# A change to a kernel

A Trainium2 kernel in raw Bass. Each change is traced through the code before it is run; then its result is given, and at the end why.

## The inputs

From the reference program:

~~~python
D_MODEL = 1024
BATCH = 1
SEQ = 1024
DEPTH = 2
DEC_BATCH = 1
DEC_SEQ = 32
PAST_LEN = 512
CHUNK = 64
Q_BLOCK = 128
D_HEAD = 64
H_A = (D_MODEL // 2) // D_HEAD
B_WIDTH = D_MODEL // 2
G_B = 4
B_CHUNK = 128
H_C = (D_MODEL // 2) // D_HEAD
KV_C = max(1, H_C // 4)
H_IDX = 4
D_IDX = 64
TOPK_MAX = 256
D_D = D_MODEL // 2
CONV_W = 3
D_FF = 4 * D_MODEL
N_EVEN = (DEPTH + 1) // 2
N_ODD = DEPTH // 2
EPS = 1e-6
NEG = -1e30
EVEN_SPLITS = (H_A * D_HEAD, H_A * D_HEAD, H_A * D_HEAD, B_WIDTH, B_WIDTH)
ODD_SPLITS = (H_C * D_HEAD, KV_C * D_HEAD, KV_C * D_HEAD, H_IDX * D_IDX, D_IDX, H_IDX, D_D, D_D, D_D)
EVEN_IN = sum(EVEN_SPLITS)
ODD_IN = sum(ODD_SPLITS)
MIX_OUT = H_A * D_HEAD + B_WIDTH
kernel_name = 'hybrid_streaming_encoder_step'
_drawn_inputs = setup_inputs
def setup_inputs(seed: int = 0) -> dict:
    key = jax.random.key(seed)
    ks = iter(jax.random.split(key, 32))
    def nrm(shape, scale=1.0):
        return jax.random.normal(next(ks), shape, jnp.float32) * scale
    def gain(shape):
        return 1.0 + 0.05 * nrm(shape)
    return {
        'x_prompt': nrm((BATCH, SEQ, D_MODEL)),
        'x_sample': nrm((DEC_BATCH, DEC_SEQ, D_MODEL)),
        'cache_a_k': nrm((N_EVEN, DEC_BATCH, PAST_LEN, H_A, D_HEAD)),
        'cache_a_v': nrm((N_EVEN, DEC_BATCH, PAST_LEN, H_A, D_HEAD)),
        'cache_c_k': nrm((N_ODD, DEC_BATCH, PAST_LEN, KV_C, D_HEAD)),
        'cache_c_v': nrm((N_ODD, DEC_BATCH, PAST_LEN, KV_C, D_HEAD)),
        'cache_c_kidx': nrm((N_ODD, DEC_BATCH, PAST_LEN, D_IDX)),
        'state_d_conv': nrm((N_ODD, DEC_BATCH, CONV_W - 1, D_D)),
        'norm_mix_g': gain((DEPTH, D_MODEL)),
        'norm_ffn_g': gain((DEPTH, D_MODEL)),
        'w_in_even': nrm((N_EVEN, D_MODEL, EVEN_IN), D_MODEL ** -0.5),
        'gq_a': gain((N_EVEN, D_HEAD)),
        'gk_a': gain((N_EVEN, D_HEAD)),
        'g_b': gain((N_EVEN, B_WIDTH)),
        'ws_b': nrm((N_EVEN, G_B, B_CHUNK, B_CHUNK), B_CHUNK ** -0.5),
        'bs_b': gain((N_EVEN, G_B, B_CHUNK)),
        'w_out_even': nrm((N_EVEN, MIX_OUT, D_MODEL), MIX_OUT ** -0.5),
        'w_in_odd': nrm((N_ODD, D_MODEL, ODD_IN), D_MODEL ** -0.5),
        'gq_c': gain((N_ODD, D_HEAD)),
        'gk_c': gain((N_ODD, D_HEAD)),
        'conv_w_d': nrm((N_ODD, CONV_W, D_D), CONV_W ** -0.5),
        'w_out_odd': nrm((N_ODD, MIX_OUT, D_MODEL), MIX_OUT ** -0.5),
        'w_ffn1': nrm((DEPTH, D_MODEL, D_FF), D_MODEL ** -0.5),
        'w_ffn2': nrm((DEPTH, D_FF, D_MODEL), D_FF ** -0.5),
    }
def setup_inputs(seed=0):
    import zlib
    import numpy as np
    out = dict(_drawn_inputs(seed))
    spreads = {}
    factors = {'gq_a': 4.208, 'gq_c': 8.0}
    for name, (base, spread) in spreads.items():
        noise = np.random.default_rng([zlib.crc32(name.encode()), seed]).standard_normal(out[name].shape)
        drawn = base * np.exp(spread * noise) if base else spread * noise
        out[name] = __import__('jax').numpy.asarray(drawn.astype(out[name].dtype))
    for name, factor in factors.items():
        out[name] = (out[name] * factor).astype(out[name].dtype)
    return out
~~~

## The kernel

This version passes the check below. Parts that the changes do not touch are left out, as marked.

~~~python
from contextlib import ExitStack
import concourse.bass as bass
from concourse import mybir
F32 = mybir.dt.float32
F32R = mybir.dt.float32r
BF16 = mybir.dt.bfloat16
I32 = mybir.dt.int32
ALU = mybir.AluOpType
ACT = mybir.ActivationFunctionType
P = 128
D = 1024
KT = D // P
TP, TS = 1024, 32
NT = TP + TS
NTT = 9
NCH, CH = 3, NT // 3
FF = 4096
PAST = 512
PT = PAST // P
HD = 64
NH = 8
EPS = 1e-6
NEG = -1e30
SC_UP = 2.0 ** 24
BIG = 2.0 ** 100
QC = 512
UN = 2048
EQ, EK, EV, EU, EVB = 0, 4, 8, 12, 16
OQ, OK, OV, OKI, OB, OC, OH = 0, 4, 5, 8, 9, 13, 17
NZ = 21
ODD_UNITS = [(896, 196), (768, 128), (0, 256), (256, 256), (512, 256),
             (1604, 256), (1860, 256), (2116, 256), (2372, 256), (1092, 256), (1348, 256)]
U_EIN, U_EOUT, U_F0, U_OIN, U_OOUT, U_F1 = 0, 10, 14, 46, 57, 61
J_N0 = 0
J_EIN = 1
E_UNITS = [0, 2, 4, 7, 9, 11, 13, 16, 22, 25]
E_COLS = [2048, 2304, 1536, 1792, 0, 256, 512, 768, 1024, 1280]
E_SVB, E_SQ, E_RQ, E_SK, E_RK = 6, 15, 18, 24, 27
J_EOUT = J_EIN + 31
J_F0 = J_EOUT + 8
J_OI = J_F0 + 160
J_OIN = J_OI + 3
J_OS = J_OIN + 10
J_OR = J_OIN + 15
J_OOUT = J_OIN + 24
J_F1 = J_OOUT + 8
NCHUNK = FF // 256
TOPK = 256
TOPK_S = (PAST + TS) // 4
SCORE0 = [0, 0, 0] + [sum(P * (b + 1) for b in range(2, n)) for n in range(3, 9)]
SC_S = sum(P * (b + 1) for b in range(2, 8))
def tok(i):
    return i * P, (P if i < 8 else TS)
def build_encoder(nc, dram):
    ctx = ExitStack()
    with ctx:
        base = (nc.sbuf_base + 31) // 32 * 32
        def at(name, offset, shape, dtype=F32):
            return nc.alloc_sbuf_tensor_at(name, shape, dtype, offset=base + offset)
        def sem(name):
            return ctx.enter_context(nc.semaphore(name))
        ZB = NT * 4
        o_z = 0
        o_h = o_z + NZ * ZB
        o_w = o_h + 2 * KT * ZB
        o_e = o_w + 6 * UN * 4
        o_f = o_e + (SC_S + PAST + TS) * 4
        Z = at("Z", o_z, [P, NZ, NT])
        xT = at("xT", o_z, [P, KT, NT])
        hid = at("hid", o_h + 4 * ZB, [P, 2, 2, 2, NT], F32R)
        rbuf = at("rbuf", o_h + 12 * ZB, [P, 2, NT])
        hz = at("hz", o_z + KT * ZB, [P, 6, 2, NT], F32R)
        sqt = at("sqt", o_z + 20 * ZB, [P, NT])
        h = at("h", o_h, [P, KT, 2, NT], F32R)
        stage = at("stage", o_w, [P, 2, UN])
        w_sp = at("w_sp", o_w + 2 * UN * 4, [P, 2, 2, UN], F32R)
# ... lines 77 to 88 left out
        G_MIX, G_FFN, G_QA, G_KA, G_VB, G_QC, G_KC, G_CW = 0, 16, 32, 33, 34, 38, 39, 40
# ... lines 90 to 110 left out
        PS = ctx.enter_context(nc.psum_tensor("PS", [P, 8, 512], F32))
        def psz(j):
            s = 3 * (j % 2)
            return PS[:, s:s + 3, 0:CH]
        def tri3(a):
            return a.rearrange("p (c n) -> p c n", c=NCH)
        spill = nc.dram_tensor("x_spill", [P, KT * NT], F32).ap()
        w_stage = [sem("w_stage0"), sem("w_stage1")]
        w_hi_done = sem("w_hi_done")
        w_split = sem("w_split")
        job_done = sem("job_done")
        set_free = [sem("set_free0"), sem("set_free1")]
# ... lines 123 to 150 left out
            def __init__(self, eng, s):
                self.eng, self.s, self.n, self.loop = eng, s, 0, 0
            def link(self, ins):
                self.mark(ins)
                self.sync()
            def mark(self, ins):
                self.n += 1
                ins.then_inc(self.s, 1)
            def sync(self):
                self.eng.wait_ge(self.s, self.n + self.loop)
            def begin(self, i, per):
                self.loop, self.first, self.per = i * per, self.n, per
            def end(self, times):
                assert self.n == self.first + self.per
                self.n, self.loop = self.first + self.per * times, 0
        def evacuated(eng, j, dj2=0):
            eng.wait_ge(set_free[j % 2], j // 2 + 1 + dj2)
        def out_start(eng, dst, src, **kw):
            eng.dma_start(dst, src, **kw).then_inc(out_dma, 16)
            outs[0] += 1
        def tile_ready(eng, blk, k):
            eng.wait_ge(h_ready, 8 * blk + k + 1)
        def gemm_tile(pe, j, slot, nk, wcol, wstep, m, rhs, dj2=0, blk=None, between=None, at_k=5, ks=range(KT)):
            if j >= 2:
                pe.wait_ge(set_free[j % 2], j // 2 + dj2)
            out = psz(j)
            for i, k in enumerate(ks[:nk]):
                if between is not None and i == at_k:
                    between()
                if blk is not None:
                    tile_ready(pe, blk, i)
                for n, (a, b) in enumerate(((0, 0), (0, 1), (1, 0))):
                    lhs = w_sp[:, slot, a, k * wstep + wcol:k * wstep + wcol + m]
                    for c in range(NCH):
                        mm = pe.matmul(out[0:m, c, :], lhs, rhs(k, b)[:, c * CH:(c + 1) * CH],
                                       start=(i == 0 and n == 0), stop=(i == nk - 1 and n == 2))
            mm.then_inc(job_done, 1)
        def ffn_h(k, b):
            return hz[:, k, b, :] if k < 6 else h[:, k - 6, b, :]
        def gemm_in_unit(pe, u, j, widths=(P, P), du=0, dj2=0, blk=None, rhs=lambda k, b: h[:, k, b, :]):
            pe.wait_ge(w_split, u + 1 + du)
            for t, m in enumerate(widths):
                gemm_tile(pe, j + t, u % 2, KT, t * P, 256, m, rhs, dj2,
                          blk if t == 0 else None)
        def pe_ffn(pe, u0, j0, blkh, c0, times):
            pe.wait_ge(w_split, u0 + 1)
            gemm_tile(pe, j0, u0 % 2, KT, 0, 256, P, ffn_h, blk=blkh)
            pe.wait_ge(ss_add, 7 * times)
            for b in range(2):
# ... lines 200 to 202 left out
            pe.matmul(PS[:, 6, 0:TS], ones[:, :], rstd[:, TP:NT], start=True, stop=True).then_inc(ss_done, 1)
            gemm_tile(pe, j0 + 1, u0 % 2, KT, P, 256, P, ffn_h)
            def chunk(c, first_up=True, du=0, dj2=0, dh=0):
                u, j = u0 + 2 * c + 1, j0 + 2 + 10 * c
                if first_up:
                    gemm_in_unit(pe, u, j, du=du, dj2=dj2, rhs=ffn_h)
                    u, j = u + 1, j + 2
                pe.wait_ge(w_split, u + 1 + du)
                pe.wait_ge(hid_ready, c0 + 2 * c + 2 + dh)
                for m in range(KT):
                    gemm_tile(pe, j + m, u % 2, 2, m * P, D, P, lambda k, b: hid[:, c % 2, k, b, :], dj2)
            with pe.Fori(0, 7) as i:
                for c in range(2):
# ... lines 216 to 223 left out
            def up(c, dj2=0, dt=0):
                j = j0 if c == 0 else j0 + 2 + 10 * (c - 1)
                for t in range(2):
                    n = c0 + 2 * c + t
                    evacuated(act, j + t, dj2)
                    x = rbuf[:, t, :]
                    act.activation(x, x, ACT.Square).then_inc(s_done, 1)
                    act.wait_ge(s_done, n + 1 + dt)
                    act.activation(hid[:, c % 2, t, 0, :], x, ACT.Copy).then_inc(hhi_done, 1)
# ... lines 233 to 237 left out
        def dve_ffn(dve, ch, j0, c0, times, last=True):
            dve.wait_ge(rt_done, 3 * times)
            ch.link(dve.reciprocal(rstd[:, :], rstd[:, :]))
            def low(c, t, dt=0):
                dve.wait_ge(hhi_done, c0 + 2 * c + t + 1 + dt)
                dve.tensor_tensor(hid[:, c % 2, t, 1, :], rbuf[:, t, :], hid[:, c % 2, t, 0, :].bitcast(F32),
                                  ALU.subtract).then_inc(hid_ready, 1)
            def up(c, dj2=0, dj=0, dt=0, last=True):
                j = j0 if c == 0 else j0 + 2 + 10 * (c - 1)
                for t in range(2):
                    dve.wait_ge(job_done, j + t + 1 + dj)
                    dve.scalar_tensor_tensor(tri3(rbuf[:, t, :]), psz(j + t), 0.0, tri3(rstd[:, :]), ALU.max,
                                             ALU.mult).then_inc(set_free[(j + t) % 2], 1)
                    if t == 0 or last:
                        low(c, t, dt)
            def down(c, dj2=0, dj=0, dt=0, low_of=None):
                j = j0 + 2 + 10 * c + (2 if c < 15 else 0)
                for m in range(KT):
                    dve.wait_ge(job_done, j + m + 1 + dj)
                    dve.tensor_tensor(tri3(xT[:, m, :]), psz(j + m), tri3(xT[:, m, :]),
                                      ALU.add).then_inc(set_free[(j + m) % 2], 1)
                    if m == 0 and low_of is not None:
                        low(low_of, 1, dt)
# ... lines 261 to 269 left out
        def x_tile_ready(eng, n, m):
            if n == 0:
                eng.wait_ge(xT_ready, NTT)
            else:
                evacuated(eng, {1: J_EOUT, 2: J_F0 + 152, 3: J_OOUT, 4: J_F1 + 152}[n] + m)
        NBLK = [0, 2, 3, 5]
        GAIN = [G_MIX, G_FFN, G_MIX + 8, G_FFN + 8]
        def act_pre_ffn(act, n):
            for k in range(KT):
                x_tile_ready(act, n, k)
                if k == 0:
# ... lines 281 to 289 left out
        def dve_pre_ffn(dve, n, j0):
            dve.wait_ge(x_back, 16 * (n // 2 + 1))
            for k in range(KT):
                dve.wait_ge(job_done, j0 + k + 1)
                dve.tensor_tensor(tri3(xT[:, k, :]), psz(j0 + k), tri3(xT[:, k, :]),
# ... lines 295 to 307 left out
        def act_x_sums(act):
# ... lines 309 to 316 left out
            act.wait_ge(vmix, 16)
            for k in range(KT):
                act.activation(h[:, k, 0, :], xT[:, k, :], ACT.Copy, scale=gv[:, G_MIX + k:G_MIX + k + 1]).then_inc(hi_done, 1)
                if k == 3:
# ... lines 321 to 325 left out
        def dve_x_lo(dve, ch):
            for k in range(KT):
                dve.wait_ge(hi_done, k + 1)
                dve.scalar_tensor_tensor(h[:, k, 1, :], xT[:, k, :], gv[:, G_MIX + k:G_MIX + k + 1],
                                         h[:, k, 0, :].bitcast(F32), ALU.mult, ALU.subtract).then_inc(h_ready, 1)
                if k == 4:
                    dve_x_diag(dve, ch)
        def dve_x_diag(dve, ch):
            dve.wait_ge(xss_done, NTT + 1)
            ch.link(dve.reciprocal(xss[:, 0, :], xss[:, 1, :]))
            for i in range(NTT):
                dve.tensor_scalar(diag[:, i, :], ident[:, :], xss[:, 0, i:i + 1], None, ALU.mult).then_inc(xd_done, 1)
        def pe_x_spread(pe):
            pe.wait_ge(xd_done, NTT)
            d = diag[:, :, :].rearrange("p i n -> p (i n)")
            for c in range(NCH):
                mm = pe.matmul(psz(J_N0)[:, c, :], ones[:, :], d[:, c * CH:(c + 1) * CH], start=True, stop=True)
            mm.then_inc(job_done, 1)
# ... lines 344 to 346 left out
        def act_n2(act):
            def high(k):
                act.activation(h[:, k, 0, :], xT[:, k, :], ACT.Copy, scale=gv[:, G_MIX + 8 + k:G_MIX + 9 + k]).then_inc(hi_done, 1)
            for k in range(KT):
                if k == 7:
                    act.wait_ge(job_done, J_F0 + 160)
# ... lines 353 to 367 left out
            def add(m):
                j = J_F0 + 152 + m
                dve.wait_ge(job_done, j + 1)
                dve.tensor_tensor(tri3(xT[:, m, :]), psz(j), tri3(xT[:, m, :]), ALU.add).then_inc(set_free[j % 2], 1)
            def low(k):
                dve.wait_ge(hi_done, 25 + N2_KS.index(k))
                dve.scalar_tensor_tensor(h[:, k, 1, :], xT[:, k, :], gv[:, G_MIX + 8 + k:G_MIX + 9 + k],
                                         h[:, k, 0, :].bitcast(F32), ALU.mult, ALU.subtract).then_inc(h_ready, 1)
            def square(k):
                dve.wait_ge(sq_done, 8 + k + 1)
                if k >= 2:
                    dve.wait_ge(n2_sq, k - 1)
                dve.tensor_tensor(rstd[:, :], Z[:, N2_SQ, :] if k == 1 else rstd[:, :], Z[:, N2_SQ + k, :],
                                  ALU.add).then_inc(n2_sq, 1)
# ... lines 382 to 402 left out
        def pe_n2_spread(pe):
            pe.wait_ge(n2_sq, 7)
            for b in range(2):
                pe.matmul(PS[:, 6 + b, :], ones[:, :], rstd[:, 512 * b:512 * b + 512], start=True,
                          stop=True).then_inc(n2_sum, 1)
        def pe_n2_tail(pe):
            pe.wait_ge(n2_root, 1)
            pe.matmul(PS[:, 6, 0:TS], ones[:, :], rstd[:, TP:NT], start=True, stop=True).then_inc(n2_sum, 1)
        def act_mix(act, b, slots, done, count, stored, bytes_):
            act.wait_ge(done, count)
            act.wait_ge(stored, bytes_)
            if b == 4:
                act.wait_ge(y_done, 28)
            for k, s in enumerate(slots):
                act.activation(h[:, k, 0, :], Z[:, s, :], ACT.Copy).then_inc(hi_done, 1)
            act.wait_ge(h_ready, 8 * b + 8)
            act.dma_start(xT[:, :, :].rearrange("p k n -> p (k n)"), spill).then_inc(x_back, 16)
        def dve_mix(dve, b, slots):
            for k, s in enumerate(slots):
                dve.wait_ge(hi_done, 8 * b + k + 1)
                dve.tensor_tensor(h[:, k, 1, :], Z[:, s, :], h[:, k, 0, :].bitcast(F32),
                                  ALU.subtract).then_inc(h_ready, 1)
        def pe_outproj(pe, u0, j0, b):
            for s in range(4):
                gemm_in_unit(pe, u0 + s, j0 + 2 * s, blk=b if s == 0 else None)
# ... lines 428 to 431 left out
        def act_squares(act, s0, sq0, cnt):
            for t in range(cnt):
                act.activation(Z[:, sq0 + t, :], Z[:, s0 + t, :], ACT.Square).then_inc(zsq, 1)
        def act_root(act, r, j, cnt):
            act.wait_ge(job_done, j + 1)
            act.activation(tri3(r[0:32 * cnt, :]), psz(j)[0:32 * cnt], ACT.Sqrt,
                           bias=eps[0:32 * cnt, 0:1]).then_inc(set_free[j % 2], 1)
        def pe_sums(pe, tiles, j, q0):
            pe.wait_ge(set_free[j % 2], j // 2)
            for t, x in enumerate(tiles):
                pe.wait_ge(zsq, q0 + t + 1)
                for c in range(NCH):
                    mm = pe.matmul(psz(j)[32 * t:32 * t + 32, c, :], heads[:, :], x[:, c * CH:(c + 1) * CH],
                                   start=True, stop=True)
            mm.then_inc(job_done, 1)
        def dve_spread4(dve, ch, x):
            ch.link(dve.memset(x[:, :, :], 0.0))
            for t in range(4):
                r = slice(32 * t, 32 * t + 32)
                ins = dve.tensor_copy(x[r, t, :], spread[r, :])
                if t < 3:
                    ch.link(ins)
            ins.then_inc(sp4, 1)
        def pe_spread4(pe, x, r, j, group):
            pe.wait_ge(sp4, max(1, group))
            pe.wait_ge(zr, group + 1)
            for t in range(4):
                pe.wait_ge(set_free[(j + t) % 2], (j + t) // 2)
                for c in range(NCH):
                    mm = pe.matmul(psz(j + t)[:, c, :], x[:, t, :], r[:, c * CH:(c + 1) * CH], start=True, stop=True)
                mm.then_inc(job_done, 1)
        def dve_recip(dve, r, j, cnt):
            evacuated(dve, j)
            dve.reciprocal(r[0:32 * cnt, :], r[0:32 * cnt, :]).then_inc(zr, 1)
        def dve_scale(dve, s0, g, j, cnt):
            for t in range(cnt):
                dve.wait_ge(job_done, j + t + 1)
                dve.scalar_tensor_tensor(tri3(Z[:, s0 + t, :]), tri3(Z[:, s0 + t, :]), gv[:, g:g + 1], psz(j + t),
                                         ALU.mult, ALU.mult).then_inc(set_free[(j + t) % 2], 1)
# ... lines 471 to 474 left out
        def pe_turn(pe, bank, s, i):
            c0, m = tok(i)
            for t in range(4):
                mm = pe.transpose(PS[0:m, bank, t * P:(t + 1) * P], Z[:, s + t, c0:c0 + m], ident[:, :])
            return mm
        def pe_vb_turns(pe, items):
            pe.wait_ge(zn, 4)
            for i in items:
                if i >= 2:
                    pe.wait_ge(vb_read, i - 1)
                pe_turn(pe, 6 + i % 2, EVB, i).then_inc(vb_turned, 1)
        def pe_v_turns(pe):
            evacuated(pe, J_EIN + 26)
            evacuated(pe, J_EIN + 25)
            for i in range(NTT):
                if i >= 2:
                    pe.wait_ge(v_read, i - 1)
                pe_turn(pe, 6 + i % 2, EV, i).then_inc(v_turned, 1)
        def act_v_turns(act):
            for i in range(NTT):
                _, m = tok(i)
                act.wait_ge(v_turned, i + 1)
                act.activation(vtok[0:m, i, :], PS[0:m, 6 + i % 2, :], ACT.Copy).then_inc(v_read, 1)
        def pe_k_turns(pe):
            evacuated(pe, J_EOUT - 1)
            evacuated(pe, J_EOUT - 2)
            pe.wait_ge(v_read, NTT)
            for n in range(NTT):
                if n >= 8:
                    pe.wait_ge(turn_rd[n % 2], (n - 8) // 2 + 1)
                pe_turn(pe, n % 8, EK, n).then_inc(turned, 1)
        def read_k_turns(eng, par):
            for n in range(par, NTT, 2):
                _, m = tok(n)
                eng.wait_ge(turned, n + 1)
                if par == 0:
                    ins = eng.tensor_copy(ktok[:, n, :] if n < 8 else kts[0:m, :], PS[0:m, n % 8, :])
                else:
                    ins = eng.activation(ktok[0:m, n, :], PS[0:m, n, :], ACT.Copy)
                ins.then_inc(turn_rd[par], 1)
# ... lines 515 to 520 left out
        def pe_ws(pe):
            pe.wait_ge(ws_in, 32)
            pe.wait_ge(vb_read, NTT)
            for g in range(4):
                mm = pe.transpose(PS[:, 6, g * P:(g + 1) * P], wsb[:, g, :], ident[:, :])
            mm.then_inc(ws_t, 1)
            pe.matmul(PS[:, 7, :], ones[0:1, :], bsr[:, :], start=True, stop=True).then_inc(ws_t, 1)
        def pe_spatial(pe, items):
            pe.wait_ge(ws_rd, 3)
            for i in items:
                c0, m = tok(i)
                if i >= 2:
                    pe.wait_ge(sg_rd, 2 * i - 3)
                out = PS[:, 6 + i % 2, :].rearrange("p (g q) -> p g q", g=4)
                for g in range(4):
                    mm = pe.matmul(out[:, g, 0:m], vb_tile(i, m)[:, g * P:(g + 1) * P], wsT[0:m, g, 0:m],
                                   start=True, stop=True)
                mm.then_inc(sg_done, 1)
        def dve_vb_read(dve, items):
            for i in items:
                _, m = tok(i)
                dve.wait_ge(vb_turned, i + 1)
                dve.tensor_copy(vb_tile(i, m), PS[0:m, 6 + i % 2, :]).then_inc(vb_read, 1)
        def dve_ws(dve):
            dve.wait_ge(ws_t, 1)
            dve.tensor_copy(wsT[:, :, :], PS[:, 6, :].rearrange("p (g q) -> p g q", g=4)).then_inc(ws_rd, 1)
            dve.wait_ge(ws_t, 2)
            dve.tensor_copy(wsb[:, :, :], PS[:, 7, :].rearrange("p (g q) -> p g q", g=4)).then_inc(ws_rd, 1)
            dve.wait_ge(ws_rd, 2)
            dve.memset(wsT[64:128, :, 0:64], 0.0).then_inc(ws_rd, 1)
# ... lines 551 to 563 left out
        def pe_even_proj(pe):
            def unit(n, *between):
                pe.wait_ge(w_split, U_EIN + n + 1)
                for t in range(2):
                    gemm_tile(pe, J_EIN + E_UNITS[n] + t, n % 2, KT, t * P, 256, P, lambda k, b: h[:, k, b, :],
                              blk=0 if n == t == 0 else None, between=(lambda: pe_x_spread(pe)) if n == t == 0 else None)
                    if between:
                        between[t]()
# ... lines 572 to 594 left out
            def gelu(n0, s):
                for t in range(2):
                    evacuated(act, J_EIN + n0 + t)
                    act.activation(Z[:, s + t, :], Z[:, s + t, :], ACT.Gelu_apprx_tanh).then_inc(g_done, 1)
# ... lines 599 to 620 left out
            def out(j, s):
                j += J_EIN
                dve.wait_ge(job_done, j + 1)
                dve.tensor_tensor(tri3(Z[:, s, :]), psz(j), tri3(rstd[:, :]), ALU.mult)\
                   .then_inc(set_free[j % 2], 1)
# ... lines 626 to 659 left out
        STEPS = [(0, [0, 1, 2, 3], 0, P), (1, [0, 1], 0, 2 * P), (1, [2, 3], 0, 2 * P)]
        STEPS += [(b_, [p_], 0, (b_ + 1) * P) for b_ in (2, 3) for p_ in range(4)]
        ONE = len(STEPS)
# ... lines 663 to 666 left out
        NS = len(STEPS)
        ORDER = [0, 1, 2, 3, 8, 4, 5, 6, 7]
# ... lines 669 to 672 left out
        def zps(s):
            return PS[:, 2 * (s % 2):2 * (s % 2) + 2, :]
        def newest(s):
            return s < ONE or (s - ONE) % 2 == 0
        def columns(s):
            b, ps, k0, w = STEPS[s]
            return w if b == 8 else len(ps) * w
        def kept_at(s):
            n = columns(s)
            if s < ONE:
                return kept[s % 2], (QC if s // 2 % 2 == 0 else 2 * QC + 2) - n
            end = 2 * QC + 2 - (0 if newest(s) else columns(s - 1))
            return kept[(ONE + (s - ONE) // 2) % 2], end - n
        def kept_free(s):
            x, c0 = kept_at(s)
            for t in range(s - 1 if newest(s) else s - 2, -1, -1):
                y, d0 = kept_at(t)
                if y is x and d0 < c0 + columns(s) and c0 <= d0 + columns(t):
                    return t + 1
            return 0
        SCANS = [sum(2 * columns(x) // STEPS[x][3] for x in range(s + 1)) for s in range(NS)]
# ... lines 694 to 718 left out
        def pe_z(pe, s):
# ... lines 720 to 726 left out
            if newest(s):
                for e in range(2):
                    for n in range(len(ps)):
                        mm = pe.matmul(z[:, e, (n + 1) * w - P:(n + 1) * w], dneg_r[:, :], ident_r[:, :],
                                       start=False, stop=True, skip_group_check=True)
# ... lines 732 to 751 left out
        def pe_w_turns(pe, s, e):
            n = columns(s)
            pe.wait_ge(a_w, s + 1)
            if s >= 1:
                pe.wait_ge(a_pt[e], s)
            for c in range(0, n, P):
                m = min(P, n - c)
                mm = pe.transpose(PS[0:m, 4 + e, c:c + P], sg[s % 5][:, e, c:c + m], ident[:, :])
            mm.then_inc(a_tn[e], 1)
# ... lines 761 to 783 left out
        def w_out(eng, s, e):
            m, n = (TS, P) if columns(s) < P else (P, columns(s))
            eng.wait_ge(a_tn[e], s + 1)
            if s >= 2:
                eng.wait_ge(a_pv, s - 1)
            return wT[e][0:m, s % 2, 0:n], PS[0:m, 4 + e, 0:n]
# ... lines 790 to 817 left out
                        dve.wait_ge(a_sc, SCANS[it - 1])
                    for e in range(2):
                        dve.wait_ge(a_st, 2 * it + e + 1)
                        for c in range(0, columns(it), w):
                            at_e = x[:, e, c0 + c:c0 + c + w]
                            dve.tensor_tensor_scan(at_e[:, ::-1], zps(it)[:, e, c:c + w][:, ::-1],
                                                   ones[:, 0:1].to_broadcast([P, w]),
                                                   1.0 if newest(it) else x[:, e, c0 + w:c0 + w + 1],
                                                   ALU.mult, ALU.mult).then_inc(a_sc, 1)
        def act_stick(act):
            for t in (1, 3):
                act.wait_ge(b_kt, t + 1)
                act.activation(kpT[:, t, :], PS[:, 4 + t, :], ACT.Copy).then_inc(b_kr[1], 1)
            for it in range(NS + 3):
                if it < NS:
                    n = columns(it)
                    z = zps(it)[:, :, 0:n]
                    act.wait_ge(a_z, it + 1)
                    if it >= 5:
                        act.wait_ge(a_tn[1], it - 4)
                    act.activation(sg[it % 5][:, :, 0:n], z, ACT.Sigmoid).then_inc(a_sg, 1)
                    act.wait_ge(a_sg, it + 1)
                    for e in range(2):
                        act.activation(z[:, e, :], z[:, e, :], ACT.Sigmoid, scale=-1.0).then_inc(a_st, 1)
                if 0 <= it - 3 < NS:
                    dst, src = w_out(act, it - 3, 0)
                    act.activation(dst, src, ACT.Copy).then_inc(a_pt[0], 1)
        def pool_stick(pool):
            for s in range(NS):
                n = columns(s)
                x, c0 = kept_at(s)
                w = sg[s % 5][:, :, 0:n]
                pool.wait_ge(a_sc, SCANS[s])
                pool.tensor_tensor(w, w, x[:, :, c0 + 1:c0 + 1 + n], ALU.mult).then_inc(a_w, 1)
        r2 = lambda name, off, shape, dt=F32: at(name, o_h + off, shape, dt)
        Lb = r2("Lb", 0, [P, 6, D])
        vtc = r2("vtc", 24576, [P, NTT, P])
        ktc = r2("ktc", 29184, [P, NTT, P])
        kpTc = r2("kpTc", 33792, [P, 2, PAST])
        vptc = r2("vptc", 37888, [P, PT, P])
        m01 = r2("m01", 44032, [P, 2, 256])
        sel = Z[:, 6:9, 0:D]
        cinp = r2("cinp", 46080, [P, 4, NT + 4])
        st = r2("st", 63040, [P, 4, 72])
        yc = at("yc", o_z + OC * ZB, [P, NT + 2])
        ytap = at("ytap", o_z + (OC + 2) * ZB, [P, NT + 2])
        zslot = lambda name, s, shape: at(name, o_z + s * ZB, shape)
        qi = zslot("qi", 15, [P, 2, NT])
        kiD = zslot("kiD", 13, [P, NT])
        kipt = zslot("kipt", 14, [P, PT, P])
        kipT = at("kipT", o_z + 14 * ZB + 2112, [P, PAST])
        kitok = zslot("kitok", 17, [P, NTT, HD])
        reach = at("reach", o_z + 6 * ZB, [P, SC_S + PAST + TS], BF16)
        pT = [at(f"pT{i}", o, [P, D]) for i, o in enumerate((o_z + 6 * ZB, o_z + 6 * ZB + 4096,
                                                             o_z + OH * ZB, o_z + OH * ZB + 4096))]
        kS = Z[:, 8, :]
        kip_in, kid_in, kid_cp = sem("kip_in"), sem("kid_in"), sem("kid_cp")
        i_tp, i_rd = sem("i_tp"), sem("i_rd")
        ki_out, out_c = sem("ki_out"), sem("out_c")
        kptc = zslot("kptc", 7, [P, 2, PT, P])
        sel_done = sem("sel_done")
        spread5 = zslot("spread5", 9, [P, 5, P])
        O_SQ = [17, 18, 19, 20, 9]
        r_o = Z[:, 10, :]
        OT = [0, 1, 2, 3, 4, 5, 13, 14, 15, 16, 17, 18, 19, 20, 9, 10, 11, 12]
        OJ = [J_OIN + j for j in (0, 1, 2, 3, 4, 5, 6, 7, 8, 9, 11, 12, 13, 14, 20, 21, 22, 23)]
        cand_set, act_count = sem("cand_set"), sem("act_count")
        c_tp, c_rd = sem("c_tp"), [sem("c_rd_dve"), sem("c_rd_act")]
        ks_in, cp_in, vp_in, cst_in = sem("ks_in"), sem("cp_in"), sem("vp_in"), sem("cst_in")
        cv_done, y_done = sem("cv_done"), sem("y_done")
        cv_tp, cv_rd, out_s = sem("cv_tp"), sem("cv_rd"), sem("out_s")
        c_l, c_m, c_e, c_t, c_pv = (sem(x) for x in ("c_logits", "c_max", "c_exp", "c_turned", "c_pv"))
        c_pt = [sem("c_pt_act"), sem("c_pt_dve")]
        c_r, c_n, c_at = sem("c_recip"), sem("c_norm"), sem("c_at")
        NPAIR = 36
        BLOCKS = [0, 1, 2, 3, 8, 4, 5, 6, 7]
        ROWS = [P] * 6 + [TS]
        SC0 = [SCORE0[b] for b in range(2, 8)] + [SC_S]
        SCN = [P * (b + 1) for b in range(2, 8)] + [PAST + TS]
        ACT_BLOCKS, DVE_BLOCKS = (5, 4, 3), (2, 1, 6, 0)
        def banks(b, n, m):
            return PS[0:m, b:b + 2, :].rearrange("p b n -> p (b n)")[:, 0:n]
        def act_z_evac(act, j0, s0, n, func):
            Zf = Z[:, :, :].rearrange("p s n -> p (s n)")
            with act.Fori(0, n // 2) as i:
                for t in range(2):
                    act.wait_ge(job_done, j0 + t + 1 + i * 2)
                    dst = Zf[:, bass.ds(i * (2 * NT) + (s0 + t) * NT, NT)]
                    act.activation(tri3(dst), psz(j0 + t), func).then_inc(set_free[(j0 + t) % 2], 1)
        def pe_odd_sums(pe):
            pe.wait_ge(set_free[J_OS % 2], J_OS // 2)
            pe.wait_ge(n2_done, 3)
            for c in range(NCH):
                pe.matmul(psz(J_OS)[:, c, :], ones[0:1, :], Z[0:1, s_epsv, c * CH:(c + 1) * CH], start=True, stop=False)
            for t in range(5):
                pe.wait_ge(zsq, 13 + t)
                g = 32 * (t % 4)
                for c in range(NCH):
                    mm = pe.matmul(psz(J_OS)[g:g + 32, c, :], (heads5 if t == 4 else heads)[:, :],
                                   Z[:, O_SQ[t], c * CH:(c + 1) * CH], start=False, stop=(t > 0))
            mm.then_inc(job_done, 1)
        def pe_odd_spread(pe):
            pe.wait_ge(sp4, 2)
            pe.wait_ge(zr, 3)
            for t in range(5):
                j = J_OR + t
                pe.wait_ge(set_free[j % 2], j // 2)
                for c in range(NCH):
                    mm = pe.matmul(psz(j)[:, c, :], spread5[:, t, :], r_o[:, c * CH:(c + 1) * CH], start=True, stop=True)
                mm.then_inc(job_done, 1)
        UNITS = [(bi, t, c, min(512, SCN[bi] - c)) for bi in range(7) for t in range(2) for c in range(0, SCN[bi], 512)]
        GEMM_AT = [1, 4, 7, 10, 13, 16, 19, 21, 23]
        s_mm, s_relu, s_acc = sem("s_logits"), sem("s_relu"), sem("s_acc")
        oi_mm, oi_rd = sem("oi_chunk"), sem("oi_chunk_read")
        def s_banks(n, m, w):
            b0 = 2 * (n % 3)
            return PS[0:m, b0:b0 + 2, 0:w]
        def pe_scores(pe):
            pe.wait_ge(w_split, U_OIN + 3)
            for n, (bi, t, c, w) in enumerate(UNITS):
                if n >= 3:
                    pe.wait_ge(s_acc, 2 * n - 4)
                m = ROWS[bi]
                for e in range(2):
                    r = slice(64 * e, 64 * e + 64)
                    q = qi[r, t, (bi + 2) * P:(bi + 3) * P] if bi < 6 else qi[r, t, TP:NT]
                    if bi < 6:
                        keys = kiD[r, c:c + w]
                    else:
                        keys = kipT[r, :] if c == 0 else kiD[r, TP:NT]
                    mm = pe.matmul(s_banks(n, m, w)[:, e, :], q, keys, start=True, stop=True)
                mm.then_inc(s_mm, 1)
                if n in GEMM_AT:
                    pe_oi_part(pe, GEMM_AT.index(n))
        def pe_oi_part(pe, g):
            c, part = g // 3, g % 3
            if c == 2 and part == 0:
                pe.wait_ge(oi_rd, 1)
            terms = [(k, n, a, b) for k in range(KT) for n, (a, b) in enumerate(((0, 0), (0, 1), (1, 0)))]
            for k, n, a, b in terms[8 * part:8 * part + 8]:
                mm = pe.matmul(PS[:, 6 + c % 2, 0:CH], w_sp[:, U_OIN % 2, a, k * 256:k * 256 + P],
                               h[:, k, b, c * CH:(c + 1) * CH], start=(k == n == 0), stop=(k == KT - 1 and n == 2))
            if part == 2:
                mm.then_inc(oi_mm if c < 2 else job_done, 1)
        def pe_odd(pe):
            hh = lambda k, b: h[:, k, b, :]
            pe.wait_ge(w_split, U_OIN + 1)
            gemm_tile(pe, J_OI, U_OIN % 2, KT, P, 256, 68, hh, blk=3, ks=N2_KS)
            pe_n2_spread(pe)
            gemm_tile(pe, J_OI + 1, U_OIN % 2, KT, 0, 256, P, hh, between=lambda: pe_n2_tail(pe), at_k=2)
            evacuated(pe, J_OI)
            for i in range(NTT):
                c0, m = tok(i)
                mm = pe.transpose(PS[0:m, 7 - i // 7, (i % 7) * 68:(i % 7 + 1) * 68], Z[0:68, OKI, c0:c0 + m],
                                  ident[0:68, 0:68])
            mm.then_inc(i_tp, 1)
            def kip_turns():
                pe.wait_ge(kip_in, 32)
                pe.wait_ge(i_rd, 6)
                for i in range(PT):
                    mm = pe.transpose(PS[:, 6, i * P:(i + 1) * P], kipt[:, i, :], ident[:, :])
                mm.then_inc(i_tp, 1)
            pe.wait_ge(w_split, U_OIN + 2)
            gemm_tile(pe, J_OI + 2, (U_OIN + 1) % 2, KT, 0, 256, P, hh, between=kip_turns)
            evacuated(pe, J_OI + 1)
            evacuated(pe, J_OI + 2)
            pe.wait_ge(kid_in, 16)
            pe.wait_ge(kid_cp, 1)
            pe.wait_ge(i_rd, 7)
            pe_scores(pe)
            pe.wait_ge(s_acc, 2 * len(UNITS))
            gemm_tile(pe, J_OIN + 1, U_OIN % 2, KT, P, 256, P, hh)
            for s in range(1, 5):
                gemm_in_unit(pe, U_OIN + 2 + s, J_OIN + 2 * s)
            pe_odd_sums(pe)
            gemm_in_unit(pe, U_OIN + 7, J_OIN + 11)
            gemm_in_unit(pe, U_OIN + 8, J_OIN + 13)
            pe_odd_spread(pe)
            gemm_in_unit(pe, U_OIN + 9, J_OIN + 20)
            gemm_in_unit(pe, U_OIN + 10, J_OIN + 22)
            evacuated(pe, J_OOUT - 1)
            evacuated(pe, J_OOUT - 2)
            for n in range(6):
                s, b0 = (OV, 4) if n < 3 else (OK, -3)
                for t in range(3):
                    i = (n % 3) * 3 + t
                    c0, m = tok(i)
                    mm = pe.transpose(PS[0:m, b0 + n, t * P:(t + 1) * P], Z[:, s, c0:c0 + m], ident[:, :])
                if n == 2:
                    pe.wait_ge(cst_in, 16)
                    for j in range(2):
                        mm = pe.transpose(PS[:, 6, 3 * P + 4 * j:3 * P + 4 * j + 4], crow[0:4, j, :], ident[0:4, 0:4])
                mm.then_inc(c_tp, 1)
            pe.wait_ge(cp_in, 64)
            for n in range(2):
                for i in range(PT):
                    mm = pe.transpose(PS[:, 7 - 4 * n, i * P:(i + 1) * P], kptc[:, n, i, :], ident[:, :])
                mm.then_inc(c_tp, 1)
            pe.wait_ge(c_rd[0], 5)
            pe.wait_ge(c_rd[1], 6)
            pe.wait_ge(ks_in, 32)
            for it in range(NPAIR + 3):
                if it == 8:
                    pe.wait_ge(cv_done, 6)
                    for n, c in enumerate((NT + 2, TP)):
                        for j in range(2):
                            mm = pe.transpose(PS[0:4, 1, (2 * n + j) * P:(2 * n + j + 1) * P], cinp[:, :, c + j], ident[:, :])
                        mm.then_inc(cv_tp, 1)
                if it < NPAIR:
                    b, p = BLOCKS[it // 4], it % 4
                    g = p // 2
                    c0, m = tok(b)
                    if it >= 1:
                        pe.wait_ge(c_m, 2 * it)
                    if b < 8:
                        for c in range(0, (b + 1) * P, 512):
                            w = min(512, (b + 1) * P - c)
                            for e in range(2):
                                keys = Z[:, OK, :] if g == e else kS
                                r = slice(64 * e, 64 * e + 64)
                                mm = pe.matmul(PS[:, 2 * e + c // 512, 0:w], Z[r, OQ + p, c0:c0 + P], keys[r, c:c + w],
                                               start=True, stop=True)
                                if c + w == (b + 1) * P:
                                    mm.then_inc(c_l, 1)
                    else:
                        for e in range(2):
                            r = slice(64 * e, 64 * e + 64)
                            pe.matmul(PS[0:TS, 2 * e, :], Z[r, OQ + p, TP:NT], kpTc[r, 0 if g == e else 1, :],
                                      start=True, stop=True)
                        for e in range(2):
                            keys = Z[:, OK, :] if g == e else kS
                            r = slice(64 * e, 64 * e + 64)
                            pe.matmul(PS[0:TS, 2 * e + 1, 0:TS], Z[r, OQ + p, TP:NT], keys[r, TP:NT],
                                      start=True, stop=True).then_inc(c_l, 1)
                if 0 <= it - 2 < NPAIR:
                    pe_p_turns(pe, 2 * (it - 2))
                if 0 <= it - 3 < NPAIR:
                    pe_pv(pe, it - 3)
                if 0 <= it - 2 < NPAIR:
                    pe_p_turns(pe, 2 * (it - 2) + 1)
            pe.wait_ge(c_at, 9)
            pe_outproj(pe, U_OOUT, J_OOUT, 4)
        def pe_p_turns(pe, t):
            b, e = BLOCKS[t // 8], t % 2
            pe.wait_ge(c_n, t + 1)
            if t >= 1:
                pe.wait_ge(c_pt[1 - e], (t - 1) // 2 + 1)
            if b < 8:
                for kt in range(b + 1):
                    mm = pe.transpose(PS[:, 4 + kt // 4, (kt % 4) * P:(kt % 4 + 1) * P],
                                      Lb[:, t % 6, kt * P:(kt + 1) * P], ident[:, :])
            else:
                for kt in range(5):
                    w = P if kt < 4 else TS
                    mm = pe.transpose(PS[0:w, 4, kt * TS:(kt + 1) * TS],
                                      Lb[0:TS, t % 6, kt * P:kt * P + w], ident[0:TS, 0:TS])
            mm.then_inc(c_t, 1)
        def pe_pv(pe, i):
            q, b, p = i // 4, BLOCKS[i // 4], i % 4
            g = p // 2
            for e in range(2):
                pe.wait_ge(c_pt[e], i + 1)
            if p == 0 and q >= 2:
                pe.wait_ge(c_at, q - 1)
            if p == 0 and b == 8:
                pe.wait_ge(vp_in, 16)
            n, m = (b + 1, P) if b < 8 else (5, TS)
            for kt in range(n):
                for e in range(2):
                    w = pT[(2 * i + e) % 4]
                    if b < 8:
                        w, v = w[:, kt * P:(kt + 1) * P], vtc[:, kt, g * HD:(g + 1) * HD]
                    elif kt < 4:
                        w, v = w[:, kt * TS:(kt + 1) * TS], vptc[:, kt, g * HD:(g + 1) * HD]
                    else:
                        w, v = w[0:TS, kt * TS:(kt + 1) * TS], vtc[0:TS, 8, g * HD:(g + 1) * HD]
                    mm = pe.matmul(PS[64 * e:64 * e + 64, 6 + q % 2, p * P:p * P + m], v, w,
                                   start=(kt == 0), stop=(kt == n - 1))
            mm.then_inc(c_pv, 1)
        def act_odd(act, ch):
            evacuated(act, J_OI)
            act.activation(kiD[0:64, :], Z[0:64, OKI, :], ACT.Copy).then_inc(kid_cp, 1)
            def oi_chunk(c):
                dst = Z[:, OT[0], c * CH:(c + 1) * CH]
                if c < 2:
                    act.wait_ge(oi_mm, c + 1)
                    act.activation(dst, PS[:, 6 + c, 0:CH], ACT.Copy).then_inc(oi_rd, 1)
                else:
                    act.wait_ge(job_done, J_OIN + 1)
                    act.activation(dst, PS[:, 6, 0:CH], ACT.Copy).then_inc(set_free[J_OIN % 2], 1)
            for n, (bi, t, c, w) in enumerate(UNITS):
                act.wait_ge(s_mm, n + 1)
                x = s_banks(n, ROWS[bi], w)
# ... lines 1111 to 1113 left out
            oi_chunk(2)
            act.wait_ge(s_acc, 2 * len(UNITS))
            act.wait_ge(ki_out, 32)
            def count(n):
                act.wait_ge(cand_set, n + 1)
                for bi in ACT_BLOCKS:
                    r = slice(SC0[bi], SC0[bi] + SCN[bi])
                    act.activation(reach[:, r], score[:, r], ACT.Sign, scale=-1.0, bias=bs_[:, n % 2, bi:bi + 1],
                                   accum_out=bs_[:, 2, bi:bi + 1]).then_inc(act_count, 1)
# ... lines 1123 to 1166 left out
        def pt_out(eng, t):
            b, e = BLOCKS[t // 8], t % 2
            x = pT[t % 4]
            eng.wait_ge(c_t, t + 1)
            if t >= 4:
                eng.wait_ge(c_pv, t // 2 - 1)
            pieces = ((x[:, 0:(b + 1) * P], banks(4, (b + 1) * P, P)),) if b < 8 else \
                     ((x[0:TS, P:P + TS], PS[0:TS, 4, P:P + TS]), (x[:, 0:P], PS[:, 4, 0:P]))
            for dst, src in pieces:
                ins = eng.activation(dst, src, ACT.Copy) if e == 0 else eng.tensor_copy(dst, src)
            ins.then_inc(c_pt[e], 1)
        def dve_odd(dve, ch):
            def out(j, dst, r, m=P):
                dve.wait_ge(job_done, j + 1)
                dve.tensor_tensor(tri3(dst), psz(j)[0:m], tri3(Z[0:m, r, :]), ALU.mult).then_inc(set_free[j % 2], 1)
# ... lines 1182 to 1193 left out
            dve.wait_ge(i_rd, 7)
            for n, (bi, t, c, w) in enumerate(UNITS):
                m = ROWS[bi]
                tile = bi + 2 if bi < 6 else 8
                s = score[0:m, SC0[bi] + c:SC0[bi] + c + w]
                dve.wait_ge(s_relu, n + 1)
                for e in range(2):
                    x, hh = s_banks(n, m, w)[:, e, :], 2 * t + e
                    v = wi[0:m, tile, hh:hh + 1]
                    if hh == 0:
                        dve.tensor_scalar(s, x, v, None, ALU.mult).then_inc(s_acc, 1)
                    else:
                        dve.wait_ge(s_acc, 2 * n + e)
                        dve.scalar_tensor_tensor(s, x, v, s, ALU.mult, ALU.add).then_inc(s_acc, 1)
                if t == 1 and c + w == SCN[bi] and bi < 6:
                    dve.wait_ge(s_acc, 2 * n + 2)
                    ch.link(dve.memset(score[0:64, SC0[bi] + SCN[bi] - 64:SC0[bi] + SCN[bi]], NEG))
            CNT, KV, KEPT, THR, UP, LOW = range(2, 8)
# ... lines 1212 to 1215 left out
            up_ = lambda r: state[:, r, 0:7].bitcast(I32)
            dve.wait_ge(s_acc, 2 * len(UNITS))
            dve.wait_ge(oi_rd, 2)
            ch.mark(dve.memset(f(CNT), 0.0))
# ... lines 1220 to 1291 left out
            LE = CNT
# ... lines 1293 to 1409 left out
        def sp_odd(sp_, weights):
            w = cols(dram["w_in_odd"][0])
            def unit(n):
                c, width = ODD_UNITS[n]
                weights(U_OIN + n, w[:, :, c:c + width], width)
            unit(0)
            unit(1)
# ... lines 1417 to 1462 left out
        rows = lambda w: w.rearrange("(r p) n -> p r n", p=P)
        stage_in = [stage[:, s, :].rearrange("p (k n) -> p k n", k=KT) for s in range(2)]
        stage_dn = [stage[:, s, :].rearrange("p (k n) -> p k n", k=2) for s in range(2)]
        CONSTS = 3
        @block.sync
        def _(sp_):
# ... lines 1469 to 1484 left out
            def weights(u, src, width=256, du=0):
                s = u % 2
                if u >= 2:
                    sp_.wait_ge(w_split, u - 1 + du)
                dst = stage_in[s][:, :, 0:width] if src.shape[1] == KT else stage_dn[s]
                sp_.dma_start(dst, src).then_inc(w_stage[s], 16)
            def gate_weights():
                sp_.dma_start(wsb[:, :, :], dram["ws_b"][0].rearrange("g p q -> p g q")).then_inc(ws_in, 16)
                sp_.dma_start(bsr[:, :], dram["bs_b"].rearrange("a g p -> a (g p)")).then_inc(ws_in, 16)
            def ffn_units(u0, w1, w2):
                weights(u0, w1[:, :, 0:256])
                with sp_.Fori(0, NCHUNK - 1) as c:
                    weights(u0 + 1, w1[:, :, bass.ds(c * 256 + 256, 256)], du=c * 2)
                    weights(u0 + 2, w2[:, bass.ds(c * 2, 2), :], du=c * 2)
                weights(u0 + 31, w2[:, 30:32, :])
# ... lines 1500 to 1535 left out
        def _(pool):
# ... lines 1537 to 1545 left out
            def last_job(u):
                if u < U_EOUT:
                    return J_EIN + E_UNITS[u] + 1
                for u0, j0, n in ((U_EOUT, J_EOUT, 4), (U_OOUT, J_OOUT, 4)):
                    if u0 <= u < u0 + n:
                        return j0 + 2 * (u - u0) + 1
                if U_OIN <= u < U_OOUT:
                    n = u - U_OIN
                    return J_OI + 2 * n + (1 if n in (0, 7, 8) else 6 if n > 8 else 0)
                u0, j0 = (U_F0, J_F0) if u < U_OIN else (U_F1, J_F1)
                n = u - u0
                if n == 0:
# ... lines 1558 to 1561 left out
            def split(u, du=0, ds=0, dj=0):
# ... lines 1563 to 1569 left out
                for q in range(0, UN, 512):
                    pool.wait_ge(w_hi_done, 4 * u + q // 512 + 1 + 4 * du)
                    lo = pool.tensor_tensor(w_sp[:, s, 1, q:q + 512], stage[:, s, q:q + 512],
                                            w_sp[:, s, 0, q:q + 512].bitcast(F32), ALU.subtract)
                lo.then_inc(w_split, 1)
            def split_ffn(u0):
                for n in range(3):
                    split(u0 + n)
                with pool.Fori(0, NCHUNK - 2) as i:
                    for n in (3, 4):
                        split(u0 + n, du=i * 2, ds=i * 16, dj=i * 10)
                split(u0 + 31)
# ... lines 1582 to 1588 left out
            split_ffn(U_F0)
            split(U_OIN)
            pool.wait_ge(n2_sq, 7)
            split(U_OIN + 1)
            for u in range(U_OIN + 2, U_OOUT + 1):
                split(u)
            pool_odd(pool)
# ... lines 1596 to 1662 left out
        def _(pe):
            pe.wait_ge(consts, CONSTS)
            for i in range(NTT):
                c0, m = tok(i)
                pe.wait_ge(x_in[i], 16)
                if i >= 4:
                    pe.wait_ge(xT_ready, i - 3)
                for k in range(KT):
                    mm = pe.transpose(PS[:, 2 * (i % 4) + k // 4, (k % 4) * P:(k % 4) * P + m],
                                      xtok[0:m, i, k * P:(k + 1) * P], ident[0:m, 0:m])
# ... lines 1673 to 1682 left out
            pe_ffn(pe, U_F1, J_F1, 5, 32, 2)
            for m in range(KT):
                x_tile_ready(pe, 4, m)
            for i in range(NTT):
                c0, m = tok(i)
                if i >= 4:
                    pe.wait_ge(y_rd[i % 2], (i - 4) // 2 + 1)
                for k in range(KT):
                    mm = pe.transpose(PS[0:m, 2 * (i % 4) + k // 4, (k % 4) * P:(k % 4 + 1) * P],
                                      xT[:, k, c0:c0 + m], ident[:, :])
                mm.then_inc(y_tp, 1)
_INS = ["x_prompt", "x_sample", "cache_a_k", "cache_a_v", "cache_c_k", "cache_c_v", "cache_c_kidx", "state_d_conv",
        "norm_mix_g", "norm_ffn_g", "w_in_even", "gq_a", "gk_a", "g_b", "ws_b", "bs_b", "w_out_even",
        "w_in_odd", "gq_c", "gk_c", "conv_w_d", "w_out_odd", "w_ffn1", "w_ffn2"]
_OUTS = [("y_prompt", (1, TP, D)), ("y_sample", (1, TS, D)),
# ... lines 1698 to 1705 left out
def kernel(**inputs):
# ... lines 1707 to 1712 left out
    for name in _INS:
        a = _np.ascontiguousarray(inputs[name])
        arrays[f"in_{name}"] = a
        dram[name] = nc.dram_tensor(f"in_{name}", a.shape, _mybir.dt.from_np(a.dtype), kind="ExternalInput").ap()
    for name, shape in _OUTS:
        dram[name] = nc.dram_tensor(f"out_{name}", shape, _mybir.dt.float32, kind="ExternalOutput").ap()
# ... lines 1719 to 1722 left out
~~~

## The check

Each version is built for the chip and then run in the instruction-level simulator with its race detector on. The run must end, and the outputs must be finite and agree with the reference within bounds. A version can fail by a data race, a semaphore race, a deadlock, NaN or inf, wrong values, a read of memory that it has not written, or a refusal by the build. The simulator fills memory that was never written with NaN and refuses most reads of bytes that still belong to an earlier tile. The race detector takes semaphore waits and drains, with what follows from them, as order. Queue order serves between TensorE's matmuls and transposes, except in the row-tile case below; on another engine it does not order a compute instruction's write after an earlier compute instruction's read, whatever the distance. It also counts as data races, when nothing orders them, two engines on one PSUM bank and 32-partition quadrant, reads included; two matmuls from different row tiles of one tiling mode into one bank and quadrant; and two Pool instructions in which different Q7 cores both read or both write the same 16 partitions, the cores being counted from each operand's start partition. A wait on an engine's compute instruction covers its earlier compute instructions. Most reads of SBUF or PSUM bytes last written under another tensor's name are refused, padding included.

## Change 1, to the kernel above

~~~diff
--- before.py
+++ after.py
@@ -930,10 +930,9 @@
         s_mm, s_relu, s_acc = sem("s_logits"), sem("s_relu"), sem("s_acc")
         oi_mm, oi_rd = sem("oi_chunk"), sem("oi_chunk_read")
         def s_banks(n, m, w):
-            b0 = 2 * (n % 3)
+            b0 = 4 - 2 * (n % 3)
             return PS[0:m, b0:b0 + 2, 0:w]
         def pe_scores(pe):
-            pe.wait_ge(w_split, U_OIN + 3)
             for n, (bi, t, c, w) in enumerate(UNITS):
                 if n >= 3:
                     pe.wait_ge(s_acc, 2 * n - 4)
@@ -950,6 +949,8 @@
                 if n in GEMM_AT:
                     pe_oi_part(pe, GEMM_AT.index(n))
         def pe_oi_part(pe, g):
+            if g == 0:
+                pe.wait_ge(w_split, U_OIN + 3)
             c, part = g // 3, g % 3
             if c == 2 and part == 0:
                 pe.wait_ge(oi_rd, 1)
@@ -985,8 +986,9 @@
             pe.wait_ge(kid_cp, 1)
             pe.wait_ge(i_rd, 7)
             pe_scores(pe)
+            pe.wait_ge(s_acc, 2 * len(UNITS) - 2)
+            gemm_tile(pe, J_OIN + 1, U_OIN % 2, KT, P, 256, P, hh)
             pe.wait_ge(s_acc, 2 * len(UNITS))
-            gemm_tile(pe, J_OIN + 1, U_OIN % 2, KT, P, 256, P, hh)
             for s in range(1, 5):
                 gemm_in_unit(pe, U_OIN + 2 + s, J_OIN + 2 * s)
             pe_odd_sums(pe)
~~~

### Trace

1. Hunks in the diff's order.
 - `s_banks`: `b0` becomes `4 - 2 * (n % 3)`. This moves the PSUM bank pair of each score unit for PE, ACT and DVE, which all call `s_banks`.
 - `pe_scores`: the wait `w_split >= U_OIN + 3` leaves the top.
 - `pe_oi_part`: the same wait appears for `g == 0`.
 - `pe_odd`: before `gemm_tile(pe, J_OIN + 1, ...)` the wait on `s_acc` drops to `2 * len(UNITS) - 2`. The full wait moves behind that tile, ahead of `gemm_in_unit` for `s = 1..4`.

2. Numbers. `SCN` is 384, 512, 640, 768, 896, 1024, 544. Chunks of 512 give 1, 1, 2, 2, 2, 2, 2 per `t`, so the units number 2+2+4+4+4+4+4 = 24, n = 0..23. The last is `(6, 1, 512, 32)` with 32 rows. Job bases: `J_EOUT` = 32, `J_F0` = 40, `J_OI` = 200, `J_OIN` = 203, hence `J_OIN + 1` = 204.

3. New banks: n=0 uses 4-5, n=1 uses 2-3, n=2 uses 0-1, n=3 uses 4-5 again; n=12 uses 4-5; n=21 uses 4-5, n=22 uses 2-3, n=23 uses 0-1. Is reuse still guarded? At n=3 `pe.wait_ge(s_acc, 2 * n - 4)` asks for 2, which is both increments of unit 0, the previous owner of 4-5. At n=23 it asks for 42, both of unit 20, the previous owner of 0-1. The period of three is unchanged, so reuse holds.

4. Can the first units meet old contents? Units 0 and 1 now take banks 4-5 and 2-3. Job 201 sits in `psz` banks 3-5 and job 202 in banks 0-2. `evacuated(pe, J_OI + 1)` and `evacuated(pe, J_OI + 2)` stand before `pe_scores`, so all six banks are drained. Banks 6 and 7 belong to `pe_oi_part` and are not reached by `b0 + 1 <= 5`.

5. Does the moved `w_split` wait leave an operand unguarded? Score matmuls read `qi`, `kiD` and `kipT`, none in `w_sp`. `qi` is covered by the evacuations of 201 and 202, as far as printed lines go; `kiD` by `kid_in` and `kid_cp`; `kipT` by `i_rd >= 7`. The first `w_sp` read is `pe_oi_part(pe, 0)`, after unit 1, and its new wait precedes the matmuls. Later parts follow on the same queue with the wait met. `split` is partly left out, but a later PE wait on an increment that PE already needed adds no cycle: unit 0 and 1 simply run earlier.

6. Which banks does job 204 write? `psz(204)`: `s = 3 * (204 % 2)` = 0, so `PS[:, 0:3, 0:352]`, banks 0, 1, 2, all 128 partitions. Under the old numbering n=23 was in 4-5 and only n=22 (2-3) and n=21 (0-1) overlapped. Under the new one n=23 is in 0-1.

7. Does `s_acc >= 46` cover unit 23? DVE increments once per `e`: unit 22 brings 45 and 46, unit 23 brings 47 and 48. The wait at 46 covers unit 22 in bank 2, and leaves both DVE reads of unit 23 outside: `dve.scalar_tensor_tensor(s, x, v, s, ...)` for e=0 reads `PS[0:32, 0, 0:32]` and for e=1 `PS[0:32, 1, 0:32]`. ACT's relu work on that unit starts only after `act.wait_ge(s_mm, n + 1)` with 24.

8. Could another PE wait close this? Between unit 23 and job 204 stands `pe_oi_part(pe, 8)`; its only wait is `oi_rd >= 1` at part 0 of c=2, that is g=6, long before. `gemm_tile` waits `set_free[0] >= 102`, which job 202's evacuation already supplies. `blk` and `between` are None. The only remaining wait is 46. Nothing orders job 204's first matmuls (c=0 in bank 0, c=1 in bank 1, partitions 0-127) after DVE's 47 and 48.

9. Nature of the overlap: the same bytes, columns 0-31 of banks 0 and 1, quadrant 0, TensorE writing and VectorE reading. The Trainium skill's PSUM page says hardware does not arbitrate two engines on one bank and quadrant; it raises `PSUM_COLLISION`, and readers get wrong data. The eight matmuls of part 8 give time but no order.

10. The relocated full wait: `s_acc >= 48` precedes `gemm_in_unit` at job 205 in banks 3-5, so the later tiles are fully ordered. No hang arises, since DVE's 47 and 48 depend on `s_relu`, not on job 204.

11. Weighing: reversed rotation and relaxed wait would each stand alone, but together they leave unit 23's PSUM reads unordered against job 204's writes. That holds on every schedule for a detector that goes by waits. Wrong scores for the last decode chunk are only a possible later effect. The forecast is a data race in banks 0-1.

Verdict before the run: it fails with a data race (chance of passing: 3 in 100).

### Result

The version failed with a data race.

~~~text
PsumBankConflict: PSUM bank conflict (core 0): PE WRITE(PS) and the earlier DVE READ(PS) both use PSUM bank 0, partitions 0-31, and nothing orders them: the earlier instruction is DVE instruction #589 and engine PE is only synchronized with DVE instructions through #588.
Prior Instruction I-3561 : DVE TensorScalarPtr wait:S[s_acc]>=46 out=[dt.float32@score_96_set+4736:[[4768, 32], [1, 32]]] in=[dt.float32@PS_set:[[4096, 32], [1, 32]], dt.float32@wi_65_set+34:[[36, 32], [1, 1]], dt.float32@score_96_set+4736:[[4768, 32], [1, 32]]] op0=AluOpType.mult reverse0=False op1=AluOpType.add reverse1=False apply_transpose=False is_tensor_scalar_addr=False is_scalar_tensor_tensor=True is_tensor_tensor_scan=False negate_second_output=False  update:S[s_acc]++1
Current Instruction I-10115 :  PE Matmult wait:S[set_free0]>=102 out=[dt.float32@PS_set:[[4096, 128], [1, 352]]] in=[dt.float32r@h_55_set:[[16896, 128], [1, 352]], dt.float32r@w_sp_57_set+128:[[8192, 128], [1, 128]]] start_tensor_calc=True stop_tensor_calc=False tile_size=(128, 128) tile_position=(0, 0) 
~~~

## Trying a fix

Steps 6 to 8 found this: I-3561, waiting `s_acc` >= 46, is unit 23's first read, in bank 0; I-10115 is job 204's first matmul. The new `b0` line misplaces unit 23. Shifting the reversed rotation to banks 4-5 keeps the early wait; restoring 48 would undo it.

~~~diff
--- before.py
+++ after.py
@@ -931,5 +931,5 @@
         oi_mm, oi_rd = sem("oi_chunk"), sem("oi_chunk_read")
         def s_banks(n, m, w):
-            b0 = 4 - 2 * (n % 3)
+            b0 = 4 - 2 * ((n + 1) % 3)
             return PS[0:m, b0:b0 + 2, 0:w]
         def pe_scores(pe):
~~~

Units 21, 22 and 23 now take banks 2-3, 0-1 and 4-5. The wait for 46 covers units 21 and 22, and job 204 writes only banks 0-2; the wait for 48 precedes job 205 in banks 3-5. Period three keeps the reuse waits valid, and both evacuations precede unit 0. No count changes. The remaining risk is a left-out dependence on the moved `w_split` wait, which the first run may have hidden. Chance of passing: 93 in 100.

The patched version passed the check.

The run passes with all three parts of the change in place: reversed order, moved `w_split` wait, and wait for 46 before job 204. The patch cures the fault by placement and adds no order; it gives up only the starting pair, unit 0 now in banks 2-3. Unit 23 is thereby back in the pair that it held before the change. No part was tested alone, and the patched version was not run on a chip. "unit 23's first read" should be its first DVE read: ACT's relu work precedes it.

## Why change 1 failed

Two engines may use one PSUM bank and 32-partition quadrant only with order between them; the check and the Trainium skill's PSUM page both say so. Before the change, the full wait for 48 stood ahead of job 204, and unit 23 lay outside that job's banks. On a chip, by that page, overlapping accesses raise `PSUM_COLLISION` and give wrong reads; an early matmul could also overwrite the logits (not run).

The trace in hindsight. The forecast was right. Step 7 decided it, with step 6 giving the banks and step 8 finding no other PE wait. Two statements are inexact, and neither alters the verdict. Step 1 says the bank pair of each score unit moves, but units with `n % 3 == 1` stay in banks 2-3. Step 8 gives `pe_oi_part` `oi_rd` as its only wait, but the change adds a `w_split` wait at g=0, and g=8 itself waits for nothing. Step 11 lets each half stand alone. The patched version shows that the shorter wait and a reversed rotation can stand together once unit 23 is in banks 4-5. Step 5 leaned partly on left-out lines for who writes `qi` and `kipT` and for `split`, and step 10 on unseen `s_relu` increments; the patched version passes with the moved `w_split` wait.

To carry over. When a PSUM bank rotation or a wait count changes, recompute which accesses the count leaves out and which banks and quadrants they use, and compare them with those that the other engine uses before the next wait that covers them.
